# A change to a kernel

A Trainium2 kernel in Tile for eight cores. Each change is traced through the code before it is run; then its result is given, and at the end why.

## The inputs

From the reference program:

~~~python
D_MODEL = 2048
BATCH = 1
SEQ = 256
DEPTH = 2
CHUNK = 64
N_MIXERS = 2
N_A = (DEPTH + N_MIXERS - 1) // N_MIXERS
N_B = DEPTH // N_MIXERS
NORM_EPS = 1e-6
SGU_BLOCK = 128
SGU_WIDTH = 2 * D_MODEL
SGU_GROUPS = 16
SGU_GROUP_DIM = SGU_WIDTH // SGU_GROUPS
MLA_HEADS = 16
Q_LORA_RANK = 448
KV_LORA_RANK = 512
QK_NOPE_DIM = 128
QK_ROPE_DIM = 64
V_HEAD_DIM = 128
MLA_WIDTH = MLA_HEADS * V_HEAD_DIM
ROPE_THETA = 10000.0
Q_BLOCK = 128
kernel_name = "hybrid_sgu_mla_adaln_sandwich"
_drawn_inputs = setup_float32
def setup_float32(seed: int = 0) -> dict:
    key = jax.random.key(0)
    ks = jax.random.split(key, 17)
    f32 = jnp.float32
    D = D_MODEL
    def nrm(k, shape, s):
        return jax.random.normal(k, shape, f32) * s
    def gain(k, shape):
        return 1.0 + 0.05 * jax.random.normal(k, shape, f32)
    mla_in_cols = Q_LORA_RANK + KV_LORA_RANK + QK_ROPE_DIM + MLA_WIDTH
    return {
        'x': nrm(ks[0], (BATCH, SEQ, D), 1.0),
        'c': nrm(ks[1], (BATCH, D), 1.0),
        'ada_w': nrm(ks[2], (DEPTH, D, 3 * D), 0.5 * D ** -0.5),
        'ada_b': nrm(ks[3], (DEPTH, 3 * D), 0.01),
        'pre_g': gain(ks[4], (DEPTH, D)),
        'post_g': gain(ks[5], (DEPTH, D)),
        'sgu_w_in': nrm(ks[6], (N_A, D, 3 * SGU_WIDTH), D ** -0.5),
        'sgu_norm_g': gain(ks[7], (N_A, SGU_WIDTH)),
        'sgu_w_s': nrm(ks[8], (N_A, SGU_GROUPS, SGU_BLOCK, SGU_BLOCK), SGU_BLOCK ** -0.5),
        'sgu_b_s': gain(ks[9], (N_A, SGU_GROUPS, SGU_BLOCK)),
        'sgu_w_out': nrm(ks[10], (N_A, SGU_WIDTH, D), SGU_WIDTH ** -0.5),
        'mla_w_in': nrm(ks[11], (N_B, D, mla_in_cols), D ** -0.5),
        'mla_q_norm_g': gain(ks[12], (N_B, Q_LORA_RANK)),
        'mla_kv_norm_g': gain(ks[13], (N_B, KV_LORA_RANK)),
        'mla_w_uq': nrm(ks[14], (N_B, Q_LORA_RANK, MLA_HEADS * (QK_NOPE_DIM + QK_ROPE_DIM)), Q_LORA_RANK ** -0.5),
        'mla_w_ukv': nrm(ks[15], (N_B, KV_LORA_RANK, MLA_HEADS * (QK_NOPE_DIM + V_HEAD_DIM)), KV_LORA_RANK ** -0.5),
        'mla_w_out': nrm(ks[16], (N_B, MLA_WIDTH, D), MLA_WIDTH ** -0.5),
    }
def setup_float32(seed=0):
    import zlib
    import numpy as np
    out = dict(_drawn_inputs(seed))
    spreads = {}
    factors = {'ada_b': 3.098,
     'sgu_norm_g': 5.971,
     'sgu_b_s': 4.974,
     'mla_q_norm_g': 8.0,
     'mla_kv_norm_g': 3.875}
    for name, (base, spread) in spreads.items():
        noise = np.random.default_rng([zlib.crc32(name.encode()), seed]).standard_normal(out[name].shape)
        drawn = base * np.exp(spread * noise) if base else spread * noise
        out[name] = __import__('jax').numpy.asarray(drawn.astype(out[name].dtype))
    for name, factor in factors.items():
        out[name] = (out[name] * factor).astype(out[name].dtype)
    return out
def setup_inputs():
    return {k: jnp.asarray(v).astype(jnp.bfloat16) for k, v in setup_float32(0).items()}
~~~

## The kernel

This version passes the check below.

~~~python
from concourse.replica_groups import get_cc_xor_peer_info
import numpy as np
import ml_dtypes
import concourse.bass as bass
from concourse import mybir
from concourse.masks import make_identity
BF = mybir.dt.bfloat16
F32 = mybir.dt.float32
ALU = mybir.AluOpType
ACTF = mybir.ActivationFunctionType
AX = mybir.AxisListType
ALL8 = ("core_a", "core_b", "hbm")
EPS = 1e-6
SYNC = mybir.DependencyInfo(mybir.DependencyClass.Sync, mybir.DependencyReason.DATA)
GROUP = [list(range(8))]
def input_shard_spec():
    return {
        "sgu_norm_g": (None, ALL8),
        "sgu_w_s": (None, ALL8, None, None),
        "sgu_b_s": (None, ALL8, None),
        "sgu_w_out": (None, ALL8, None),
        "mla_w_uq": (None, None, ALL8),
        "mla_w_ukv": (None, None, ALL8),
        "mla_w_out": (None, None, ALL8),
    }
def rope_tables():
    inv = 10000.0 ** (-np.arange(0, 64, 2, dtype=np.float32) / 64.0)
    ang = np.arange(256, dtype=np.float32)[None, :] * inv[:, None]
    cos, sin = np.cos(ang), np.sin(ang)
    eye = np.eye(32)
    spread = [np.concatenate([eye] * 4, 1), np.concatenate([-eye, eye, -eye, eye], 1)]
    return np.concatenate([cos, sin, *spread], 1).astype(ml_dtypes.bfloat16)
def core_tables():
    t = np.zeros((128, 8, 10), np.float32)
    p = np.arange(128)
    for r in range(8):
        q = (r < 3) | ((r == 3) & (p < 64))
        k = ((r == 3) & (p >= 64)) | ((r > 3) & (r < 7)) | ((r == 7) & (p < 64))
        t[:, r, 0], t[:, r, 1] = q, k
        t[:, r, 2 + r] = np.where(q, 192.0 ** -0.5, 1.0)
    return t.reshape(128, 80)
def token_tables():
    return np.eye(128, dtype=np.float32).astype(ml_dtypes.bfloat16)
def row_tables():
    t = np.zeros((16, 131), np.float32)
    t[1::2, 0:128] = 1
    t[0::2, 128] = 1
    t[1::2, 129] = 1
    t[0, 130], t[1, 130] = 1 / 448, 1 / 512
    return t
def kernel(tc, ins, outs):
    nc = tc.nc
    ET = mybir.EngineType
    with tc.manual_schedule(engines={ET.SP, ET.Pool, ET.PE, ET.DVE, ET.Activation}):
        with tc.sbuf_pool(name="sb", bufs=1) as sb, tc.psum_pool(name="pp", bufs=8) as pp:
            body(tc, nc, ins, outs[0], sb, pp)
def body(tc, nc, ins, out, sb, pp):
    dve, act, gp, pe, sp = nc.vector, nc.scalar, nc.gpsimd, nc.tensor, nc.sync
    def ps(shape, dt=F32):
        return pp.tile(shape, dt, name="ps", tag="ps")
    def T(shape, dt, name, tag=None, bufs=None):
        return sb.tile(shape, dt, name=name, tag=tag or name, **({"bufs": bufs} if bufs else {}))
    def after(a, b):
        tc.add_manual_dep(a.ins, b.ins.name, SYNC, reason="pace loads behind exchanges")
    pm0 = T([128, 4], F32, "pm0"); mg0 = T([128, 8, 4], F32, "mg0")
    pmA = T([128, 2], F32, "pmA"); mgA = T([128, 8, 2], F32, "mgA")
    pmS = T([128, 2], F32, "pmS"); mgS = T([128, 8, 2], F32, "mgS")
    pmH = T([128, 2], F32, "pmH"); mgH = T([128, 8, 2], F32, "mgH")
    r1a = [T([128, 8, 16], F32, "r1a%d" % b) for b in range(2)]
    st = T([128, 4], F32, "st"); sta = T([128, 8, 4], F32, "sta")
    rv = [[T([128, 8, 128], BF, "rv%d%d" % (b, h)) for h in range(2)] for b in range(2)]
    h2o = [T([128, 256], BF, "h2o%d" % b) for b in range(2)]
    h2x = T([128, 9, 256], BF, "h2x")
    h2a = [h2x[:, 0:8], T([128, 8, 256], BF, "h2a1")]
    cqo = [T([128, 128], BF, "cqo%d" % b) for b in range(2)]
    cqa = [T([128, 8, 128], BF, "cqa%d" % b) for b in range(2)]
    ko = [T([2, 256], BF, "ko%d" % b) for b in range(2)]
    ka = [T([16, 256], BF, "ka%d" % b) for b in range(2)]
    oo = [[T([128, 128], BF, "oo%d%d" % (b, h)) for h in range(2)] for b in range(2)]
    oa = [[T([128, 8, 128], BF, "oa%d%d" % (b, h)) for h in range(2)] for b in range(2)]
    x1a = T([128, 4, 8, 128], BF, "x1a")
    x1h = [x1a[:, e] for e in range(4)]
    yo = [[T([128, 128], BF, "yo%d%d" % (b, e)) for e in range(2)] for b in range(2)]
    ya = [T([128, 2, 8, 128], BF, "ya%d" % b) for b in range(2)]
    yh = [[ya[b][:, e] for e in range(2)] for b in range(2)]
    so = [T([128, 2], F32, "so%d" % b) for b in range(2)]
    sa = [T([128, 8, 2], F32, "sa%d" % b) for b in range(2)]
    shared = [mg0, mgA, mgS, mgH, *r1a, sta, *rv[0], *rv[1], *h2a, *cqa, *ka, *oa[0], *oa[1], *sa]
    for t in ya:
        dve.memset(t[:], 0.0)
    cc_cm = tc.collective(replica_groups=GROUP, shared_outs=[t[:] for t in shared + ya + [x1a]], sems=len(shared) + 8)
    cc = cc_cm.__enter__()
    sem_of = {id(t): s for t, s in zip(shared + yh[0] + yh[1] + x1h, cc.sems)}
    def gather(dst, src, pattern="R p f -> S p R f", sizes=None):
        ap = dst if isinstance(dst, bass.AP) else dst[:]
        n = cc.remote_dma_broadcast_einops(ap, src, remote_sem=sem_of[id(dst)], repeat=pattern, sizes=sizes)
        cc.wait_inc(sem_of[id(dst)], n, acquire=[ap])
    def to_first(dst, src, slot=lambda ap, r: ap[:, r]):
        ap = dst if isinstance(dst, bass.AP) else dst[:]
        sem = sem_of[id(dst)]
        for arm in tc.SwitchCoreId([mybir.EngineType.Pool], n=128):
            r = arm.logical % 8
            peers = [get_cc_xor_peer_info(arm.logical ^ k, r ^ k, node_id_4=arm.node_id_4) for k in range(8)]
            me = peers[0]
            cc.remote_dma(slot(ap, r), src, remote_sem=sem, pid=me.peer_pid, routing_id=me.peer_routing_id, dma_engine_mask=me.peer_dma_mask)
            if r == 0:
                cc.wait_inc(sem, sum(p.peer_dma_mask.bit_count() for p in peers), acquire=[ap])
    def a2a(dst, src):
        n = cc.remote_dma_broadcast_einops(dst[:], src, remote_sem=sem_of[id(dst)], rearrange="R P S F -> S P R F")
        cc.wait_inc(sem_of[id(dst)], n, acquire=[dst[:]])
    xt = T([128, 2, 2048], BF, "xt", tag="xt")
    xv = ins["x"][0].rearrange("(b t) d -> t b d", b=2)
    for b in range(2):
        sp.dma_start(out=xt[:, b], in_=xv[:, b])
    ctr = T([16, 128], BF, "ctr")
    act.dma_start(out=ctr[:], in_=ins["c"].rearrange("o (j p) -> (o j) p", p=128))
    act.preload_act_table_set("gelu_and_others")
    pid = sp.partition_id()
    loads = []
    def load(out_, in_, gate=None, depth=3):
        d = sp.dma_start(out=out_, in_=in_)
        if len(loads) >= depth:
            after(d, loads[-depth])
        if gate is not None:
            after(d, gate)
        loads.append(d)
        return d
    sel = T([128, 16], BF, "sel")
    sp.dma_start(out=sel[:], in_=nc.inline_tensor(token_tables(), name="tok_tab")[:, bass.ds(pid * 16, 16)])
    ident = T([128, 128], BF, "ident")
    make_identity(nc, ident[:])
    ad_src = [ins["ada_w"][i].rearrange("(j p) (q c) -> p j q c", p=128, q=3) for i in range(2)]
    ada0 = []
    prr = T([24, 128], BF, "prr")
    for q in range(4):
        t = T([128, 4, 2, 256], BF, "ada0_%d" % q, tag="ada", bufs=6)
        for e in range(2):
            load(t[:, :, e], ad_src[0][:, 4 * q:4 * q + 4, e, bass.ds(pid * 256, 256)], depth=8)
        ada0.append(t)
    pid_p = gp.partition_id()
    for e in range(2):
        gp.dma_start(out=prr[6 * e:6 * e + 6], in_=ins["ada_b"].rearrange("l (q c) -> (l q) c", q=3)[:, bass.ds(pid_p * 256 + e * 128, 128)])
    for i, n in enumerate(("pre_g", "post_g")):
        for e in range(2):
            gp.dma_start(out=prr[12 + 4 * i + 2 * e:14 + 4 * i + 2 * e], in_=ins[n][:, bass.ds(pid_p * 256 + e * 128, 128)])
    gp.dma_start(out=prr[20:24], in_=ins["sgu_norm_g"].rearrange("l (r p) -> (l r) p", p=128))
    nhalf = T([128, 2], F32, "nhalf")
    gp.memset(nhalf[:], -0.5)
    ones = T([128, 128], BF, "ones")
    gp.memset(ones[:], 1.0)
    epc = T([128, 1], F32, "epc")
    gp.memset(epc[:], EPS)
    ctp = ps([128, 1024], BF)
    pe.transpose(ctp[:, 0:16], ctr[:], ident[0:16, 0:16])
    cond = T([128, 16], BF, "cond")
    cth = T([128, 16], F32, "cth")
    chf = T([128, 16], F32, "chf")
    act.activation(cth[:], ctp[:, 0:16], ACTF.Tanh, scale=0.5)
    dve.tensor_scalar(chf[:], ctp[:, 0:16], 0.5, None, ALU.mult)
    dve.scalar_tensor_tensor(cond[:], cth[:], 1.0, chf[:], ALU.add, ALU.mult)
    ssq = T([128, 4], F32, "ssq")
    scr = T([128, 2048], BF, "scr")
    rsx = T([128, 2], F32, "rsx")
    xn = T([128, 2, 2048], BF, "xn", tag="xn")
    def x_sq(b):
        act.activation(scr[:, 0:1024], xt[:, b, 0:1024], ACTF.Square, accum_out=ssq[:, 2 * b:2 * b + 1])
        dve.scalar_tensor_tensor(scr[:, 1024:2048], xt[:, b, 1024:2048], 1.0, xt[:, b, 1024:2048], ALU.mult, ALU.mult, accum_out=ssq[:, 2 * b + 1:2 * b + 2])
    def x_rs(b):
        dve.tensor_tensor(rsx[:, b:b + 1], ssq[:, 2 * b:2 * b + 1], ssq[:, 2 * b + 1:2 * b + 2], ALU.add)
        dve.tensor_scalar(rsx[:, b:b + 1], rsx[:, b:b + 1], 1.0 / 2048, EPS, ALU.mult, ALU.add)
        gp.tensor_tensor(rsx[:, b:b + 1], rsx[:, b:b + 1], nhalf[:, 0:1], ALU.pow)
    def x_nm(b):
        dve.tensor_scalar(xn[:, b], xt[:, b], rsx[:, b:b + 1], None, ALU.mult)
    x_sq(0); x_rs(0); x_sq(1); x_nm(0); x_rs(1); x_nm(1)
    pt = ps([128, 1024], BF)
    pa = ps([128, 4])
    warm = ps([128, 512])
    hps = [ps([128, 4, 256], BF) for _ in range(4)]
    def x_tr(b, j0, j1):
        for j in range(j0, j1):
            pe.transpose(hps[j // 4][:, j % 4, b * 128:(b + 1) * 128], xn[:, b, j * 128:(j + 1) * 128], ident[:])
    def ada_mv(q):
        for jj in range(4):
            j = 4 * q + jj
            for e in range(4):
                last = pe.matmul(pa[:, e:e + 1], lhsT=ada0[q][:, jj, e // 2, (e % 2) * 128:(e % 2) * 128 + 128], rhs=cond[:, j:j + 1], start=(j == 0 and e == 0), stop=(j == 15 and e == 3))
        return last
    xoT = T([128, 2, 16, 16], BF, "xoT")
    pxo = ps([128, 2, 16, 16])
    def x_own(b):
        for j in range(16):
            pe.matmul(pxo[:, b, j], lhsT=xt[:, b, j * 128:(j + 1) * 128], rhs=sel[:], start=True, stop=True)
    x_own(0); x_own(1)
    act.activation(xoT[:], pxo[:], ACTF.Copy)
    ada_mv(0)
    x_tr(0, 0, 16)
    ada_mv(1)
    x_tr(1, 0, 8)
    ada_mv(2)
    par = T([128, 24], F32, "par")
    pe.transpose(pt[:, 0:24], prr[:], ident[0:24, 0:24])
    dve.tensor_copy(par[:], pt[:, 0:24])
    bia = par[:, 0:12].rearrange("p (e l q) -> p l q e", e=2, l=2)
    gns = par[:, 12:20].rearrange("p (n e l) -> p n l e", n=2, e=2)
    sgn = par[:, 20:24]
    for l in range(2):
        dve.tensor_scalar(bia[:, l, 1], bia[:, l, 1], 1.0, None, ALU.add)
    mod0_ready = ada_mv(3)
    dve.tensor_tensor(pm0[:].rearrange("p (q e) -> p q e", q=2), pa[:].rearrange("p (q e) -> p q e", q=2), bia[:, 0, 0:2], ALU.add)
    dve.tensor_tensor(pm0[:, 2:4], pm0[:, 2:4], gns[:, 0, 0], ALU.mult)
    gather(mg0, pm0[:])
    x_tr(1, 8, 16)
    def keep_warm(n):
        for i in range(n):
            pe.matmul(warm[:], lhsT=ident[:], rhs=xn[:, 0, 0:512], start=(i == 0), stop=(i == n - 1))
    keep_warm(2)
    wv_src = ins["sgu_w_in"][0].rearrange("(j p) c -> p j c", p=128)
    win = [T([128, 16, 512], BF, "win%d" % i) for i in range(3)]
    def load_win(i, q, gate=None):
        load(win[i][:, 4 * q:4 * q + 4], wv_src[:, 4 * q:4 * q + 4, bass.ds(pid * 512 + i * 4096, 512)], gate)
    load_win(1, 0)
    wsr = T([128, 2, 128], BF, "wsr")
    bsb = T([128, 2, 128], BF, "bsb")
    sp.dma_start(out=wsr[:], in_=ins["sgu_w_s"][0].rearrange("g t s -> t g s"))
    sp.dma_start(out=bsb[:].rearrange("p g t -> p (g t)"), in_=ins["sgu_b_s"].rearrange("o g t -> o (g t)").broadcast_to([128, 256]))
    load_win(1, 1, mod0_ready)
    load_win(1, 2)
    load_win(1, 3)
    for q in range(4):
        load_win(0, q)
    for q in range(4):
        load_win(2, q)
    ctab = T([128, 10], F32, "ctab")
    sp.dma_start(out=ctab[:], in_=nc.inline_tensor(core_tables(), name="core_tab")[:, bass.ds(pid * 10, 10)])
    rtabs = T([32, 768], BF, "rtabs")
    sp.dma_start(out=rtabs[:], in_=nc.inline_tensor(rope_tables(), name="rope_tab")[:])
    rtab = T([16, 131], F32, "rtab")
    sp.dma_start(out=rtab[:], in_=nc.inline_tensor(row_tables(), name="row_tab")[:])
    wo = T([128, 4, 2048], BF, "wo")
    wo_src = ins["sgu_w_out"][0].rearrange("(c p) d -> p c d", p=128)
    for q in range(4):
        load(wo[:, q], wo_src[:, q])
    adr = {}
    def load_adr(n, gate=None):
        l, q = [(0, 2), (1, 0), (1, 1), (1, 2)][n]
        for e in range(2):
            adr[n, e] = T([128, 8, 256], BF, "adr%d%d" % (n, e), tag="ada", bufs=6)
            load(adr[n, e][:], ad_src[l][:, 8 * e:8 * e + 8, q, bass.ds(pid * 256, 256)], gate if e == (n == 1) else None, depth=(3, 3, 3, 5)[n])
    for n in (0, 2):
        load_adr(n)
    rtb = T([16, 130], BF, "rtb")
    pe_dup = T([128, 128], BF, "pe_dup")
    pe_swp = T([128, 128], BF, "pe_swp")
    gp.memset(pe_dup[0:64], 0.0)
    gp.memset(pe_swp[0:64], 0.0)
    for h in range(2):
        o = 64 * h
        gp.tensor_copy(pe_dup[64:128, o:o + 64], ident[64:128, 64:128])
        gp.tensor_copy(pe_swp[64:128, o:o + 32], ident[64:128, 96:128])
        gp.tensor_copy(pe_swp[64:128, o + 32:o + 64], ident[64:128, 64:96])
    qr = T([128, 2, 256], BF, "qr")
    kr = T([128, 2, 256], BF, "kr")
    gp.memset(qr[:], 0.0)
    gp.memset(kr[:], 0.0)
    for h in range(2):
        for b in range(2):
            m = 64 * (1 - h) + 32 * b
            gp.memset(qr[m:m + 1, h, 128 * b:128 * b + 64], 1.0)
            gp.memset(kr[m:m + 1, h, 128 * b + 64:128 * b + 128], -1e30)
    gcr = T([8, 128], BF, "gcr")
    gp.memset(gcr[:], 1.0)
    gq, gk = ins["mla_q_norm_g"], ins["mla_kv_norm_g"]
    gp.dma_start(out=gcr[0:3], in_=gq[:, 0:384].rearrange("o (s p) -> (o s) p", p=128))
    gp.dma_start(out=gcr[3:4, 0:64], in_=gq[:, 384:448])
    gp.dma_start(out=gcr[3:4, 64:128], in_=gk[:, 0:64])
    gp.dma_start(out=gcr[4:7], in_=gk[:, 64:448].rearrange("o (s p) -> (o s) p", p=128))
    gp.dma_start(out=gcr[7:8, 0:64], in_=gk[:, 448:512])
    hT = T([128, 16, 256], BF, "hT")
    for j in range(16):
        src = hps[j // 4][:, j % 4, :]
        r, e = j // 2, j % 2
        if j % 2 == 0:
            dve.tensor_scalar(hT[:, j], src, mg0[:, r, 2 + e:3 + e], mg0[:, r, e:e + 1], ALU.mult, ALU.add)
        else:
            act.activation(hT[:, j], src, ACTF.Identity, bias=mg0[:, r, e:e + 1], scale=mg0[:, r, 2 + e:3 + e])
    vps = [ps([128, 512]) for b in range(2)]
    for j in range(16):
        for b in range(2):
            pe.matmul(vps[b][:], lhsT=hT[:, j, b * 128:(b + 1) * 128], rhs=win[1][:, j], start=(j == 0), stop=(j == 15))
    vg = T([128, 2, 512], BF, "vg")
    scv = T([128, 512], BF, "scv")
    for b in range(2):
        act.activation(vg[:, b], vps[b][:], ACTF.Gelu, accum_out=st[:, 2 * b:2 * b + 1])
        dve.scalar_tensor_tensor(scv[:], vg[:, b], 1.0, vg[:, b], ALU.mult, ALU.mult, accum_out=st[:, 2 * b + 1:2 * b + 2])
    gather(sta, st[:])
    wsT = T([128, 2, 128], BF, "wsT")
    def spatial_weights():
        pt = ps([128, 1024], BF)
        for g in range(2):
            pe.transpose(pt[:, g * 128:g * 128 + 128], wsr[:, g], ident[:])
        dve.tensor_copy(wsT[:].rearrange("p g t -> p (g t)"), pt[:, 0:256])
        for g in range(2):
            gp.memset(wsT[64:128, g, 0:64], 0.0)
    ug = T([128, 4, 256], BF, "ug")
    pu = [ps([128, 2, 256]) for _ in range(2)]
    for j in range(16):
        if j == 8:
            spatial_weights()
        for c in range(4):
            pe.matmul(pu[c // 2][:, c % 2], lhsT=win[0][:, j, c * 128:(c + 1) * 128], rhs=hT[:, j], start=(j == 0 and c % 2 == 0), stop=(j == 15 and c % 2 == 1))
    for k in range(2):
        act.activation(ug[:, 2 * k:2 * k + 2], pu[k][:], ACTF.Gelu)
    gsel = T([128, 1], F32, "gsel")
    gsc = T([128, 8], F32, "gsc")
    msk = T([128, 2], BF, "msk")
    lst = T([128, 4], F32, "lst")
    mu2 = T([128, 2], F32, "mu2")
    lr = T([128, 2], F32, "lr")
    lv = lst[:].rearrange("p (b q) -> p b q", q=2)
    dve.tensor_reduce(lst[:], sta[:].rearrange("p s c -> p c s"), AX.X, ALU.add)
    dve.tensor_scalar(lst[:], lst[:], 1.0 / 4096, None, ALU.mult)
    dve.tensor_tensor(mu2[:], lv[:, :, 0], lv[:, :, 0], ALU.mult)
    dve.tensor_tensor(mu2[:], lv[:, :, 1], mu2[:], ALU.subtract)
    dve.tensor_scalar(lr[:], mu2[:], EPS, None, ALU.add)
    gp.tensor_tensor(lr[:], lr[:], nhalf[:], ALU.pow)
    vn = T([128, 2, 512], BF, "vn")
    for b in range(2):
        dve.tensor_scalar(vn[:, b], vg[:, b], lst[:, 2 * b:2 * b + 1], lr[:, b:b + 1], ALU.subtract, ALU.mult)
    def bl(b):
        return slice(128 * b, 128 * b + 128)
    uvm = T([128, 4, 256], BF, "uvm")
    vm = T([128, 4, 128], F32, "vm")
    yT = T([128, 4, 256], BF, "yT")
    zth = T([128, 2, 128], F32, "zth")
    zs = T([128, 2, 128], BF, "zs")
    def z_pair(b, c0):
        p = ps([128, 2, 128])
        for c in range(2):
            for j in range(16):
                pe.matmul(p[:, c], lhsT=win[2][:, j, (c0 + c) * 128:(c0 + c + 1) * 128], rhs=hT[:, j, bl(b)], start=(j == 0), stop=(j == 15))
        return p
    def z_gate(p, b, c0):
        act.activation(zth[:], p[:], ACTF.Tanh, scale=0.5)
        dve.scalar_tensor_tensor(zs[:], zth[:], 1.0, p[:], ALU.add, ALU.mult)
        dve.tensor_tensor(yT[:, c0:c0 + 2, bl(b)], zs[:], uvm[:, c0:c0 + 2, bl(b)], ALU.mult)
    def spatial_mm(b):
        p2 = ps([128, 4, 128])
        for c2 in range(4):
            pe.matmul(p2[:, c2], lhsT=vn[:, b, c2 * 128:(c2 + 1) * 128], rhs=wsT[:, c2 // 2], start=True, stop=True)
        return p2
    def spatial_out(p2, b):
        for c2 in range(4):
            dve.scalar_tensor_tensor(vm[:, c2], p2[:, c2], sgn[:, c2:c2 + 1], bsb[:, c2 // 2], ALU.mult, ALU.add)
        dve.scalar_tensor_tensor(uvm[:, :, bl(b)], ug[:, :, bl(b)], 0.5, vm[:], ALU.mult, ALU.mult)
    ypst = T([128, 2, 8, 16, 16], BF, "ypst", tag="xt")
    def out_mm(p, dt, b, d):
        for c in range(4):
            pe.matmul(p[:, dt], lhsT=wo[:, c, d * 128:(d + 1) * 128], rhs=yT[:, c, bl(b)], start=(c == 0), stop=(c == 3))
    def out_cp(b, d, n, p, eng):
        dst = ypst[:, b, :, d:d + n]
        src = p[:].rearrange("p d (r i) -> p r d i", r=8)
        return dve.tensor_copy(dst, src) if eng == 0 else act.activation(dst, src, ACTF.Copy)
    def out_send(b, h):
        a2a(rv[b][h], ypst[:, b, :, 8 * h:8 * h + 8].rearrange("p r d i -> p r (d i)"))
    def out_q(b, q, eng, split=False):
        n = 2 if split else 4
        for k in range(4 // n):
            p = ps([128, n, 128])
            for dt in range(n):
                out_mm(p, dt, b, 4 * q + n * k + dt)
            r = out_cp(b, 4 * q + n * k, n, p, (eng + k) % 2)
        if q % 2 == 1:
            out_send(b, q // 2)
        return r
    def ada_cols(acc, c0, n, st_, sp_):
        for j in range(16):
            for e in range(2):
                pe.matmul(acc[:, c0 + e:c0 + e + 1], lhsT=adr[n, j // 8][:, j % 8, e * 128:e * 128 + 128], rhs=cond[:, j:j + 1], start=(j == 0 and e == 0 and st_), stop=(j == 15 and e == 1 and sp_))
    host2 = T([128, 8192], BF, "host2", tag="win2")
    sp0 = spatial_mm(0)
    sp1 = spatial_mm(1)
    spatial_out(sp0, 0)
    zp = z_pair(0, 0)
    z_gate(zp, 0, 0)
    zp = z_pair(0, 2)
    z_gate(zp, 0, 2)
    spatial_out(sp1, 1)
    pgc = ps([128, 1024], BF)
    pe.transpose(pgc[:, 0:8], gcr[:], ident[0:8, 0:8])
    zp = z_pair(1, 0)
    z_gate(zp, 1, 0)
    dve.tensor_tensor(gsc[:], pgc[:, 0:8], ctab[:, 2:10], ALU.mult)
    dve.tensor_reduce(gsel[:], gsc[:], AX.X, ALU.add)
    dve.tensor_copy(msk[:], ctab[:, 0:2])
    dve.tensor_copy(rtb[:], rtab[:, 0:130])
    for q in range(4):
        out_q(0, q, q % 2)
    zp = z_pair(1, 2)
    z_gate(zp, 1, 2)
    act.preload_act_table_set("natural_log_exp_and_others")
    prod = [host2[:, 1024 * b:1024 * b + 1024].rearrange("p (j n t) -> p j n t", j=16, n=4) for b in range(2)]
    for b in range(2):
        act.activation(prod[b][:, :, 3], xoT[:, b], ACTF.Square)
    pgA = ps([128, 2])
    ada_cols(pgA, 0, 0, True, True)
    dve.tensor_tensor(pmA[:], pgA[:], bia[:, 0, 2], ALU.add)
    load_adr(1, dve.tensor_tensor(pmA[:], pmA[:], gns[:, 1, 0], ALU.mult))
    gather(mgA, pmA[:])
    gp0 = mgA[:].rearrange("p r e -> p (r e)")
    yg = T([128, 2, 16, 16], BF, "yg")
    x1 = T([128, 16, 32], BF, "x1")
    xA = T([128, 2, 16, 16], BF, "xA")
    r0 = T([128, 2, 16], F32, "r0"); r0b = T([128, 2, 16], BF, "r0b")
    r1 = T([128, 2, 16], F32, "r1")
    s1 = T([128, 2, 16], F32, "s1")
    yps, sumps = {}, {}
    def bc_d(v, n=16):
        return v.unsqueeze(1).broadcast_to([128, n, 16])
    def nrm_sum(b, h):
        yps[b, h] = ps([128, 8, 16])
        for s in range(8):
            pe.matmul(yps[b, h][:].rearrange("p d t -> p (d t)"), lhsT=ident[:], rhs=rv[b][h][:, s], start=(s == 0), stop=(s == 7))
    def nrm_yg(b, h):
        js = slice(8 * h, 8 * h + 8)
        dve.tensor_tensor(yg[:, b, js], yps[b, h][:], gp0[:, js].unsqueeze(2).broadcast_to([128, 8, 16]), ALU.mult)
        act.activation(prod[b][:, js, 0], yps[b, h][:], ACTF.Square)
    def nrm_prod(b, h):
        nrm_yg(b, h)
        nrm_pr(b, h)
    def nrm_pr(b, h):
        js = slice(8 * h, 8 * h + 8)
        dve.tensor_tensor(prod[b][:, js, 1], yg[:, b, js], xoT[:, b, js], ALU.mult)
        act.activation(prod[b][:, js, 2], yg[:, b, js], ACTF.Square)
    def nrm_red(b):
        sumps[b] = ps([128, 4, 16])
        for j in range(16):
            pe.matmul(sumps[b][:], lhsT=ones[:], rhs=prod[b][:, j], start=(j == 0), stop=(j == 15))
    def nrm_r0(b):
        sm_ = sumps[b]
        act.activation(r0[:, b], sm_[:, 0], ACTF.Ln, bias=epc[:], scale=1.0 / 2048)
        act.activation(r0b[:, b], r0[:, b], ACTF.Exp, scale=-0.5)
        act.activation(r0[:, b], r0[:, b], ACTF.Exp, scale=-0.5)
    def nrm_s1(b, fill=()):
        sm_ = sumps[b]
        fill = list(fill)
        def step():
            if fill:
                fill.pop(0)()
        dve.tensor_tensor(s1[:, b], sm_[:, 2], r0[:, b], ALU.mult)
        step()
        dve.scalar_tensor_tensor(s1[:, b], sm_[:, 1], 2.0, s1[:, b], ALU.mult, ALU.add)
        step()
        dve.tensor_tensor(s1[:, b], s1[:, b], r0[:, b], ALU.mult)
        step()
        dve.tensor_tensor(s1[:, b], s1[:, b], sm_[:, 3], ALU.add)
        step()
        dve.tensor_scalar(s1[:, b], s1[:, b], 0.0, None, ALU.max)
        while fill:
            step()
    def nrm_r1(b):
        act.activation(r1[:, b], s1[:, b], ACTF.Ln, bias=epc[:], scale=1.0 / 2048)
        act.activation(r1[:, b], r1[:, b], ACTF.Exp, scale=-0.5)
        gather(r1a[b], r1[:, b])
    def nrm_x1(b):
        x1v = x1[:, :, 16 * b:16 * b + 16]
        dve.tensor_tensor(xA[:, b], yg[:, b], bc_d(r0b[:, b]), ALU.mult)
        dve.tensor_tensor(x1v, xA[:, b], xoT[:, b], ALU.add)
    scb = T([128, 16, 16], BF, "scb")
    xs = T([128, 16, 16], BF, "xs")
    ys = T([128, 16, 16], BF, "ys")
    gp.memset(h2x[:, 8], 0.0)
    def sc_bcast():
        return mgS[:].unsqueeze(3).broadcast_to([128, 8, 2, 16])
    def by_e(v):
        return v.rearrange("p (r e) i -> p r e i", e=2)
    def x1s_send(b):
        o = h2o[b][:].rearrange("p (d i) -> p d i", i=16)
        if b == 0:
            r = dve.tensor_tensor(by_e(o), by_e(x1[:, :, 0:16]), sc_bcast(), ALU.mult)
        else:
            dve.tensor_tensor(ys[:], ys[:], bc_d(r0b[:, b]), ALU.mult)
            r = dve.tensor_tensor(o, ys[:], xs[:], ALU.add)
        gather(h2a[b], h2o[b][:])
        return r
    def b1_bcast():
        act.activation(by_e(scb[:]), sc_bcast(), ACTF.Copy)
    def b1_scaled_dve():
        return (lambda: dve.tensor_tensor(xs[:], xoT[:, 1], scb[:], ALU.mult),
                lambda: dve.tensor_tensor(ys[:], yg[:, 1], scb[:], ALU.mult))
    halves = {}
    def mod_half_mm(i):
        n = (2, 1)[i - 1]
        halves[i] = ps([128, 2])
        ada_cols(halves[i], 0, n, True, True)
    def mod_half_out(i):
        pm, mg, n = ((pmS, mgS, 2), (pmH, mgH, 1))[i - 1]
        r = dve.tensor_tensor(pm[:], halves[i][:], bia[:, 1, n - 1], ALU.add)
        if n == 2:
            r = dve.tensor_tensor(pm[:], pm[:], gns[:, 0, 1], ALU.mult)
        gather(mg, pm[:])
        return r
    wm_src = ins["mla_w_in"][0].rearrange("(j p) c -> p j c", p=128)
    host0 = T([128, 8192], BF, "host0", tag="win0")
    host1 = T([128, 8192], BF, "host1", tag="win1")
    wc = host0[:, 0:2048].rearrange("p (j c) -> p j c", j=16)
    uq = host0[:, 2048:3584].rearrange("p (s c) -> p s c", s=4)
    ukv = host0[:, 3584:6144].rearrange("p (s c) -> p s c", s=5)
    wz = host1[:, 0:4096].rearrange("p (j c) -> p j c", j=16)
    wout = host1[:, 4096:8192].rearrange("p (j c) -> p j c", j=16)
    rope = host0[:, 6144:6656].rearrange("p (j c) -> p j c", j=2)
    uqs, uks = ins["mla_w_uq"][0], ins["mla_w_ukv"][0]
    wout_src = ins["mla_w_out"][0].rearrange("(j p) c -> p j c", p=128)
    def load_wc(q, gate=None):
        load(wc[:, 4 * q:4 * q + 4], wm_src[:, 4 * q:4 * q + 4, bass.ds(pid * 128, 128)], gate, depth=3)
    def load_wz(q, gate=None):
        load(wz[:, 4 * q:4 * q + 4], wm_src[:, 4 * q:4 * q + 4, bass.ds(pid * 256 + 1024, 256)], gate, depth=3)
    gp.memset(uq[64:128, 3], 0.0)
    gp.memset(ukv[0:64, 0], 0.0)
    gp.memset(ukv[64:128, 4], 0.0)
    nrm_sum(0, 0)
    nrm_prod(0, 0)
    out_q(1, 0, 1)
    out_q(1, 1, 0)
    nrm_sum(0, 1)
    nrm_prod(0, 1)
    out_q(1, 2, 1)
    out_q(1, 3, 1, True)
    for q in range(3):
        load_wc(q)
    mod_half_mm(1)
    load_wc(3, mod_half_out(1))
    load(uq[:, 0:3], uqs[0:384].rearrange("(s p) c -> p s c", p=128), depth=5)
    nrm_red(0)
    nrm_r0(0)
    nrm_sum(1, 0)
    keep_warm(1)
    nrm_sum(1, 1)
    nrm_x1(0)
    b1_bcast()
    mod_half_mm(2)
    keep_warm(1)
    gates = []
    nrm_s1(0, [lambda: nrm_yg(1, 0), lambda: gates.append(x1s_send(0)), lambda: nrm_pr(1, 0), lambda: nrm_yg(1, 1), lambda: nrm_pr(1, 1)])
    load(ukv[64:128, 0], uks[0:64], gates[0], depth=5)
    load(ukv[0:64, 4], uks[448:512], depth=5)
    load(uq[0:64, 3], uqs[384:448], depth=5)
    load(ukv[:, 1], uks[64:192], depth=5)
    mod_half_out(2)
    nrm_r1(0)
    xs_, ys_ = b1_scaled_dve()
    xs_()
    ys_()
    nrm_red(1)
    keep_warm(2)
    prope = ps([128, 2, 256])
    for k in range(2):
        pe.matmul(prope[:, k], lhsT=rtabs[:, 512 + 128 * k:640 + 128 * k], rhs=rtabs[:, 256 * k:256 * k + 256], start=True, stop=True)
    nrm_r0(1)
    act.activation(rope, prope[:], ACTF.Copy)
    gate = x1s_send(1)
    dve.tensor_copy(h2x[:, 8].rearrange("p (r e i) -> p r e i", e=2, i=16)[:, :, :, 0], mgH[:])
    load(ukv[:, 2:4], uks[192:448].rearrange("(s p) c -> p s c", p=128), gate, depth=5)
    wqr = host2[:, 2048:2560].rearrange("p (s h c) -> p s h c", s=4, h=2)
    wqs = host2[:, 2560:3072].rearrange("p (s h c) -> p s h c", s=4, h=2)
    uqv = uq.rearrange("p s (h c) -> p s h c", h=2)
    sqo = T([128, 2, 128], BF, "sqo")
    def h2s(j):
        return h2x[:].rearrange("p r (d i) -> p d r i", i=16)[:, j]
    def h2v(b, j):
        return h2a[b][:].rearrange("p r (d i) -> p d r i", i=16)[:, j]
    cc_ = T([128, 4], F32, "cc_")
    cin = T([128, 2, 128], F32, "cin")
    def shift_c():
        p = ps([128, 1])
        for j in range(16):
            pe.matmul(p[:], lhsT=wc[:, j], rhs=h2x[:, 8, 16 * j:16 * j + 1], start=(j == 0), stop=(j == 15))
        return (lambda: dve.tensor_copy(cc_[:, 2:3], p[:]),
                lambda: dve.tensor_tensor(cc_[:, 3:4], cc_[:, 2:3], gsel[:], ALU.mult))
    def r1row(b):
        return r1a[b][:].rearrange("p r i -> p (r i)")
    def mla_in(b):
        p = ps([128, 128])
        for j in range(16):
            pe.matmul(p[:], lhsT=wc[:, j], rhs=h2v(b, j), start=(j == 0), stop=(j == 15))
        return p
    def mla_cin(b, p):
        dve.tensor_tensor(cin[:, b], p[:], r1row(b), ALU.mult)
    def mla_c(b):
        r = act.activation(cqo[b][:], cin[:, b], ACTF.Identity, bias=cc_[:, 3:4], scale=gsel[:])
        act.activation(sqo[:, b], cin[:, b], ACTF.Square, bias=cc_[:, 2:3])
        gather(cqa[b], cqo[b][:])
        return r
    def mla_ssq(b):
        pkr = ps([2, 128])
        pe.matmul(pkr[:], lhsT=msk[:], rhs=sqo[:, b], start=True, stop=True)
        dve.tensor_scalar(ko[b][:, 0:128], pkr[:], rtab[0:2, 130:131], None, ALU.mult)
        r = dve.scalar_tensor_tensor(ko[b][:, 128:256], pkr[:], rtab[0:2, 130:131], ko[b][:, 0:128], ALU.mult, ALU.subtract)
        gather(ka[b], ko[b][:], "R p f -> S (R p) f")
        return r
    x1o = T([128, 512], BF, "x1o", tag="scr")
    def x1_rows():
        pt = ps([128, 512], BF)
        for j in range(16):
            g = j // 4
            pe.transpose(pt[32 * g:32 * g + 32, (j % 4) * 128:(j % 4 + 1) * 128], x1[:, j], ident[:])
        return pt
    def x1_send(e):
        gather(x1h[e], x1o[:, 128 * e:128 * e + 128], "R (q i) f -> S (R i) q f", dict(q=8))
    QK, KV = range(4), range(5)
    qn = host0[:, 6656:7168].rearrange("p (h t) -> p h t", h=2)
    kn = host0[:, 7168:7680].rearrange("p (h t) -> p h t", h=2)
    vv = host0[:, 7680:8192].rearrange("p (k c) -> p k c", k=2)
    tq = T([128, 2, 4, 128], BF, "tq")
    rk = T([128, 2, 130], F32, "rk")
    def rt(b, w):
        return rk[:, b, 128 + w:129 + w]
    def k_up(b):
        c = cqa[b]
        pk_ = ps([128, 2, 128])
        for i, w in enumerate((pe_dup, pe_swp)):
            pe.matmul(pk_[:, i], lhsT=w[:], rhs=c[:, 7], start=True, stop=True)
        pkn = ps([128, 2, 128])
        for h in range(2):
            for s in KV:
                pe.matmul(pkn[:, h], lhsT=ukv[:, s, h * 256:h * 256 + 128], rhs=c[:, s + 3], start=(s == 0), stop=(s == 4))
        return pk_, pkn
    def k_rope(b, pk_):
        dve.tensor_tensor(tq[:, b, 2:4], pk_[:], rope[:, :, bl(b)], ALU.mult)
        for h in range(2):
            hs = slice(64 * h, 64 * h + 64)
            dve.tensor_tensor(kr[hs, h, bl(b)], tq[hs, b, 2], tq[hs, b, 3], ALU.add)
    def k_rk(b, pkn):
        prk = ps([128, 130])
        for k in range(2):
            pe.matmul(prk[:, 0:128], lhsT=rtb[:, 0:128], rhs=ka[b][:, 128 * k:128 * k + 128], start=(k == 0), stop=(k == 1))
        for k in range(2):
            pe.matmul(prk[:, 128:130], lhsT=ka[b][:, 128 * k:128 * k + 128], rhs=rtb[:, 128:130], start=(k == 0), stop=(k == 1))
        act.activation(rk[:, b], prk[:], ACTF.Ln, bias=epc[:])
        act.activation(rk[:, b], rk[:, b], ACTF.Exp, scale=-0.5)
    def k_n(b, pkn):
        dve.tensor_tensor(kn[:, :, bl(b)], pkn[:], rk[:, b, 0:128].unsqueeze(1).broadcast_to([128, 2, 128]), ALU.mult)
    def q_up(b):
        c = cqa[b]
        pr_ = ps([128, 2, 128])
        for i, w in enumerate((wqr, wqs)):
            for s in QK:
                pe.matmul(pr_[:, i], lhsT=w[:, s].rearrange("p h c -> p (h c)"), rhs=c[:, s], start=(s == 0), stop=(s == 3))
        pq = ps([128, 2, 128])
        for h in range(2):
            for s in QK:
                pe.matmul(pq[:, h], lhsT=uq[:, s, h * 192:h * 192 + 128], rhs=c[:, s], start=(s == 0), stop=(s == 3))
        dve.tensor_tensor(tq[:, b, 0:2], pr_[:], rope[:, :, bl(b)], ALU.mult)
        for h in range(2):
            hs = slice(64 * h, 64 * h + 64)
            dve.tensor_tensor(qr[hs, h, bl(b)], tq[hs, b, 0], tq[hs, b, 1], ALU.add)
        act.activation(qn[:, :, bl(b)], pq[:], ACTF.Copy)
    def v_mm(b):
        c = cqa[b]
        pv = ps([128, 256])
        for s in KV:
            pe.matmul(pv[:], lhsT=c[:, s + 3], rhs=ukv[:, s].rearrange("p (h e c) -> p h e c", h=2, e=2)[:, :, 1], start=(s == 0), stop=(s == 4))
        return pv
    def v_cp(b, pv):
        act.activation(vv[:, b], pv[:], ACTF.Copy, scale=rt(b, 1))
    mx = T([128, 4], F32, "mx"); sm = T([128, 4], F32, "sm")
    sz = T([128, 2, 2, 128], BF, "sz")
    mth = T([128, 2, 2, 128], F32, "mth", tag="vm")
    scp, pzs, pts, pos = {}, {}, {}, {}
    def i_of(b, h):
        return 2 * b + h
    def pr_of(b, h):
        return host2[:, 4608 + 256 * i_of(b, h):4608 + 256 * i_of(b, h) + 128 * (b + 1)]
    def prT_of(b, h):
        return host2[:, 5632 + 256 * i_of(b, h):5632 + 256 * i_of(b, h) + 128 * (b + 1)]
    def score(b, h):
        nk = 128 * (b + 1)
        p = ps([128, 256])
        pe.matmul(p[:, 0:nk], lhsT=qn[:, h, bl(b)], rhs=kn[:, h, 0:nk], start=True, stop=False)
        pe.matmul(p[:, 0:nk], lhsT=qr[:, h, bl(b)], rhs=kr[:, h, 0:nk], start=False, stop=True)
        scp[b, h] = p
    def soft_exp(b, h):
        i, nk = i_of(b, h), 128 * (b + 1)
        dve.tensor_reduce(mx[:, i:i + 1], scp[b, h][:, 0:nk], AX.X, ALU.max, negate=True)
        dve.tensor_tensor(mx[:, i:i + 1], mx[:, i:i + 1], rt(b, 0), ALU.mult)
        act.activation(pr_of(b, h), scp[b, h][:, 0:nk], ACTF.Exp, bias=mx[:, i:i + 1], scale=rt(b, 0), accum_out=sm[:, i:i + 1])
    def soft_nrm(b, h):
        i = i_of(b, h)
        soft_rcp(b, h)
        soft_mul(b, h)
    def soft_rcp(b, h):
        i = i_of(b, h)
        dve.reciprocal(sm[:, i:i + 1], sm[:, i:i + 1])
    def soft_mul(b, h):
        i = i_of(b, h)
        dve.tensor_scalar(pr_of(b, h), pr_of(b, h), sm[:, i:i + 1], None, ALU.mult)
    def p_tr(b, h):
        pt = ps([128, 1024], BF)
        for kb in range(b + 1):
            pe.transpose(pt[:, 128 * kb:128 * kb + 128], pr_of(b, h)[:, kb * 128:(kb + 1) * 128], ident[:])
        return lambda: dve.tensor_copy(prT_of(b, h), pt[:, 0:128 * (b + 1)])
    def pv_mm(b, h):
        po = ps([128, 128])
        for kb in range(b + 1):
            pe.matmul(po[:], lhsT=vv[:, kb, h * 128:(h + 1) * 128], rhs=prT_of(b, h)[:, 128 * kb:128 * kb + 128], start=(kb == 0), stop=(kb == b))
        pos[b, h] = po
    def o_out(b, h):
        dve.tensor_tensor(oo[b][h][:], pos[b, h][:], sz[:, b, h], ALU.mult)
        gather(oa[b][h], oo[b][h][:])
    def z_up(b, c):
        pzs[b, c] = ps([128, 128 if b else 144])
        for j in range(16):
            pe.matmul(pzs[b, c][:], lhsT=wz[:, j, c * 128:(c + 1) * 128], rhs=h2v(b, j) if b else h2s(j), start=(j == 0), stop=(j == 15))
    zc = T([128, 2, 2, 128], F32, "zc", tag="vn")
    def z_t(b, c):
        dve.tensor_tensor(zc[:, b, c], pzs[b, c][:, 0:128], r1row(b), ALU.mult)
        if b == 0:
            dve.tensor_copy(cc_[:, c:c + 1], pzs[b, c][:, 128:129])
    def z_s(b, c):
        dve.tensor_scalar(zc[:, b, c], zc[:, b, c], cc_[:, c:c + 1], -40.0, ALU.add, ALU.max)
    def z_sig(b, c):
        act.activation(mth[:, b, c], zc[:, b, c], ACTF.Exp, scale=-1.0)
        act.activation(mth[:, b, c], mth[:, b, c], ACTF.Ln, bias=1.0)
        act.activation(mth[:, b, c], mth[:, b, c], ACTF.Exp, scale=-1.0)
    def z_mul(b, c):
        dve.tensor_tensor(sz[:, b, c], zc[:, b, c], mth[:, b, c], ALU.mult)
    yps2 = {}
    sqy = T([128, 512], BF, "sqy", tag="scv")
    gpb = T([128, 256], F32, "gpb")
    def o_proj(b, h):
        if h == 0:
            yps2[b] = [ps([128, 128]) for _ in range(2)]
        for e in range(2):
            for r in range(8):
                pe.matmul(yps2[b][e][:], lhsT=oa[b][h][:, r], rhs=wout[:, 2 * r + h, 128 * e:128 * e + 128], start=(h == 0 and r == 0), stop=(h == 1 and r == 7))
    def y_out(b, fill=None):
        for e in range(2):
            es = slice(128 * e, 128 * e + 128)
            if e == 1 and fill:
                fill()
            def scale():
                dve.tensor_tensor(yo[b][e][:], yps2[b][e][:], gpb[:, es], ALU.mult)
            def square():
                act.activation(sqy[:, 0:128], yps2[b][e][:], ACTF.Square, accum_out=so[b][:, e:e + 1])
            for op in (scale, square) if e == 0 else (square, scale):
                op()
        to_first(yh[b][0], yo[b][0][:])
        gather(sa[b], so[b][:])
        to_first(yh[b][1], yo[b][1][:])
    rf = T([128, 2], F32, "rf")
    fo = T([128, 2, 2048], BF, "fo", tag="xn")
    def final_rf(b):
        dve.tensor_reduce(rf[:, b:b + 1], sa[b][:].rearrange("p r o -> p (r o)"), AX.X, ALU.add)
        act.activation(rf[:, b:b + 1], rf[:, b:b + 1], ACTF.Ln, bias=epc[:], scale=1.0 / 2048)
        act.activation(rf[:, b:b + 1], rf[:, b:b + 1], ACTF.Exp, scale=-0.5)
    def final_scale(b, q):
        dve.tensor_scalar(fo[:, b, 512 * q:512 * q + 512].rearrange("p (r e c) -> p r e c", r=2, e=2), ya[b][:, :, 2 * q:2 * q + 2].rearrange("p e r c -> p r e c"), rf[:, b:b + 1], None, ALU.mult)
    def final(b):
        def v(t):
            return t.rearrange("p (r e c) -> p r e c", r=2, e=2)
        def w(t):
            return t.rearrange("p (h c) -> p h c", h=4)
        dst = [fo[:, b, 512 * q:512 * q + 512] for q in range(4)]
        res = [x1a[:, :, 2 * q + b] for q in range(4)]
        srcs = [ya[b][:, :, 2 * q:2 * q + 2].rearrange("p e r c -> p r e c") for q in range(4)]
        def scale(q):
            act.activation(v(dst[q]), srcs[q], ACTF.Copy, scale=rf[:, b:b + 1])
        def add(q, eng=dve):
            eng.tensor_tensor(w(dst[q]), w(dst[q]), res[q], ALU.add)
        def store(q, eng):
            eng.dma_start(out=out[0, b * 128:(b + 1) * 128, 512 * q:512 * q + 512], in_=dst[q])
        scale(1)
        scale(3)
        if b == 0:
            add(0)
            store(0, sp)
            final_scale(0, 2)
            final_rf(1)
            add(2)
            store(2, sp)
            add(3)
            add(1, gp)
            store(3, sp)
            store(1, sp)
        else:
            final_scale(1, 0)
            final_scale(1, 2)
            add(0)
            store(0, sp)
            add(2)
            store(2, act)
            add(3)
            add(1, gp)
            store(3, sp)
            store(1, act)
    p0 = mla_in(0)
    sc_ = shift_c()
    keep_warm(3)
    nrm_s1(1, [lambda: None, lambda: None, lambda: mla_cin(0, p0), *sc_])
    nrm_r1(1)
    gate = mla_c(0)
    load_wz(0, gate)
    nrm_x1(1)
    dve.tensor_copy(wqr, uqv[:, :, :, 128:192])
    dve.tensor_copy(wqs[:, :, :, 0:32], uqv[:, :, :, 160:192])
    dve.tensor_copy(wqs[:, :, :, 32:64], uqv[:, :, :, 128:160])
    p1 = mla_in(1)
    px1 = x1_rows()
    mla_cin(1, p1)
    gate = mla_c(1)
    act.activation(x1o[:], px1[:], ACTF.Copy)
    mla_ssq(0)
    pk0, pkn = k_up(0)
    mla_ssq(1)
    k_rope(0, pk0)
    for q in range(1, 4):
        load_wz(q, gate if q == 1 else None)
    for q in range(4):
        load(wout[:, 4 * q:4 * q + 4], wout_src[:, 4 * q:4 * q + 4], depth=5)
    load_adr(3)
    q_up(0)
    k_rk(0, pkn)
    k_n(0, pkn)
    pk1, pkn1 = k_up(1)
    k_rope(1, pk1)
    v_cp(0, v_mm(0))
    k_rk(1, pkn1)
    q_up(1)
    k_n(1, pkn1)
    score(0, 0); score(0, 1)
    v1 = v_mm(1)
    soft_exp(0, 0); soft_exp(0, 1)
    score(1, 0); score(1, 1)
    soft_exp(1, 0); soft_exp(1, 1)
    v_cp(1, v1)
    hold = T([128, 2], F32, "hold")
    gp.tensor_copy(hold[:], wout[:, 12, 0:2])
    for e in range(3):
        x1_send(e)
    z_up(0, 0); z_up(0, 1)
    soft_nrm(0, 0); soft_nrm(0, 1)
    soft_nrm(1, 0)
    z_t(0, 0)
    soft_rcp(1, 1)
    z_s(0, 0)
    z_sig(0, 0)
    soft_mul(1, 1)
    c0, c1 = p_tr(0, 0), p_tr(0, 1)
    z_t(0, 1)
    c0()
    z_s(0, 1)
    z_sig(0, 1)
    c1()
    z_up(1, 0)
    pv_mm(0, 0); pv_mm(0, 1)
    z_mul(0, 0)
    z_t(1, 0)
    o_out(0, 0)
    z_s(1, 0)
    z_sig(1, 0)
    z_mul(0, 1)
    o_out(0, 1)
    x1_send(3)
    z_up(1, 1)
    z_t(1, 1)
    c0, c1 = p_tr(1, 0), p_tr(1, 1)
    c0()
    z_s(1, 1)
    z_sig(1, 1)
    c1()
    pg = ps([128, 2])
    ada_cols(pg, 0, 3, True, True)
    gpo = T([128, 2], F32, "gpo")
    gd = T([128, 2, 128], BF, "gd")
    pv_mm(1, 0); pv_mm(1, 1)
    z_mul(1, 0)
    dve.tensor_tensor(gpo[:], pg[:], bia[:, 1, 2], ALU.add)
    o_out(1, 0)
    dve.tensor_tensor(gpo[:], gpo[:], gns[:, 1, 1], ALU.mult)
    dve.tensor_scalar(gd[:, 0], ident[:], gpo[:, 0:1], None, ALU.mult)
    z_mul(1, 1)
    dve.tensor_scalar(gd[:, 1], ident[:], gpo[:, 1:2], None, ALU.mult)
    o_out(1, 1)
    o_proj(0, 0)
    p = ps([128, 256])
    for q in range(2):
        pe.matmul(p[:, q * 128:(q + 1) * 128], lhsT=ones[:], rhs=gd[:, q], start=True, stop=True)
    dve.tensor_copy(gpb[:], p[:])
    o_proj(0, 1)
    y_out(0)
    o_proj(1, 0); o_proj(1, 1)
    final_rf(0)
    y_out(1, lambda: final_scale(0, 0))
    final(0)
    final(1)
    cc_cm.__exit__(None, None, None)
~~~

## The check

Each version is built for the chip and then run in the instruction-level simulator with its race detector on. The run must end, and the outputs must be finite and agree with the reference within bounds. A version can fail by a data race, a semaphore race, a deadlock, NaN or inf, wrong values, a read of memory that it has not written, or a refusal by the build. The simulator fills memory that was never written with NaN and refuses most reads of bytes that still belong to an earlier tile. Tile gives a tile its slot at its first write; tiles of one tag take their slots in the order in which the code first writes them, while other ready work may be reordered; a deadlock over slots is found when the kernel is built.

## Change 1, to the kernel above

~~~diff
--- before.py
+++ after.py
@@ -86,11 +86,10 @@
     so = [T([128, 2], F32, "so%d" % b) for b in range(2)]
     sa = [T([128, 8, 2], F32, "sa%d" % b) for b in range(2)]
     shared = [mg0, mgA, mgS, mgH, *r1a, sta, *rv[0], *rv[1], *h2a, *cqa, *ka, *oa[0], *oa[1], *sa]
-    for t in ya:
-        dve.memset(t[:], 0.0)
-    cc_cm = tc.collective(replica_groups=GROUP, shared_outs=[t[:] for t in shared + ya + [x1a]], sems=len(shared) + 8)
+    cc_cm = tc.collective(replica_groups=GROUP, shared_outs=[t[:] for t in shared + ya + [x1a]], sems=len(shared) + 16)
     cc = cc_cm.__enter__()
     sem_of = {id(t): s for t, s in zip(shared + yh[0] + yh[1] + x1h, cc.sems)}
+    sent_of = {id(t): s for t, s in zip(yh[0] + yh[1] + x1h, cc.sems[len(shared) + 8:])}
     def gather(dst, src, pattern="R p f -> S p R f", sizes=None):
         ap = dst if isinstance(dst, bass.AP) else dst[:]
         n = cc.remote_dma_broadcast_einops(ap, src, remote_sem=sem_of[id(dst)], repeat=pattern, sizes=sizes)
@@ -102,7 +101,8 @@
             r = arm.logical % 8
             peers = [get_cc_xor_peer_info(arm.logical ^ k, r ^ k, node_id_4=arm.node_id_4) for k in range(8)]
             me = peers[0]
-            cc.remote_dma(slot(ap, r), src, remote_sem=sem, pid=me.peer_pid, routing_id=me.peer_routing_id, dma_engine_mask=me.peer_dma_mask)
+            cc.remote_dma(slot(ap, r), src, remote_sem=sem, pid=me.peer_pid, routing_id=me.peer_routing_id, dma_engine_mask=me.peer_dma_mask, local_sem=sent_of[id(dst)])
+            cc.wait_inc(sent_of[id(dst)], me.peer_dma_mask.bit_count(), acquire_for_writing=[src])
             if r == 0:
                 cc.wait_inc(sem, sum(p.peer_dma_mask.bit_count() for p in peers), acquire=[ap])
     def a2a(dst, src):
@@ -578,6 +578,8 @@
                 lambda: dve.tensor_tensor(cc_[:, 3:4], cc_[:, 2:3], gsel[:], ALU.mult))
     def r1row(b):
         return r1a[b][:].rearrange("p r i -> p (r i)")
+    for t in ya:
+        gp.memset(t[:], 0.0)
     def mla_in(b):
         p = ps([128, 128])
         for j in range(16):
~~~

### Trace

1. The hunks in order.
   - Setup: `dve.memset(t[:], 0.0)` over `ya[0]` and `ya[1]` goes. `sems` becomes `len(shared) + 16`. `sent_of` maps the eight slices in `yh[0] + yh[1] + x1h` to semaphores.
   - `to_first`: `local_sem=sent_of[id(dst)]` is added, and each arm gains a wait on it with `acquire_for_writing=[src]`.
   - Before `mla_in`: `gp.memset(t[:], 0.0)` for both `ya`, now on Pool and inside the collective.

2. Semaphore count and mapping. `shared` holds 4 (`mg0, mgA, mgS, mgH`) + 2 `r1a` + 1 `sta` + 4 `rv` + 2 `h2a` + 2 `cqa` + 2 `ka` + 4 `oa` + 2 `sa` = 23. The first map uses 23 + 4 + 4 = 31 semaphores, indices 0..30. The slice `cc.sems[31:]` of 39 gives indices 31..38, eight for eight names. The sets are disjoint. `yh` and `x1h` keep their APs alive, so each `id` stays unique, and `to_first(yh[b][e], ...)` passes the same objects. Four of the new semaphores, those of `x1h`, are never used. 39 is far from the core's 256.

3. Does the new wait match its increments? Each `sent_of` semaphore has one send per core: `yh[0][0]`, `yh[0][1]`, `yh[1][0]`, `yh[1][1]`, one `to_first` call each. The awaited number is `me.peer_dma_mask.bit_count()`, for the same mask as is given to that send. Core 0 sums the same bit counts over eight peers for the remote semaphore, so one increment per masked engine is the unit this code already uses. No second send shares the semaphore, so no other increment can meet the wait.

4. Can the wait hang? In arm r = 0 the order is send, wait for own send, wait for all eight arrivals. In arms r = 1..7 it is send and wait for own send. A send needs `yo[b][e]`, made by DVE from `yps2`, and waits for nothing later on Pool. Core 0's wait for arrivals needs the peers' `y_out`, which needs core 0's `oa[b][h]` gathers; those precede `y_out` on Pool. No cycle closes. `src` is an SBUF tile written once, so acquiring it for writing blocks no later writer.

5. Who writes `ya` before it is read? On core 0, eight arrivals fill `ap[:, r]`, r = 0..7, for each e. To cores 1..7 nobody sends, yet `final` reads `ya[b]`, so zeros must come from the memset. `gp.memset` covers the whole [128, 2, 8, 128] BF tile, 4096 bytes per partition, ahead of `final_scale` in the code. Pool may write SBUF. The readers on DVE and ACT depend on it through the tile, so NaN does not remain.

6. The sharper question: may a peer's write to core 0's `ya` meet core 0's own memset? The old memset stood before `cc_cm.__enter__()`; the new one does not. A peer sends `yh[0][0]` after `y_out(0)`, which reads `yps2[0]`, accumulated from `oa[0][h][:, r]` for all r, including r = 0. That slice comes from core 0's `gather(oa[0][h], ...)`. Core 0 traces that gather long after the memsets; `gather(cqa[0])`, `ka`, `oa` all lie between. For b = 1 the chain runs through `oa[1]`. So every peer write follows a core 0 send that sits behind the memset.

7. Is that send after the memset's completion? The Trainium skill's GPSIMD page says consecutive Pool instructions are no barrier between the Q7 cores, though each core starts the next after finishing its share. Between memset and send stand `gp.tensor_copy(hold[:], ...)`, many sends and cross-core round trips. No printed line makes another engine wait for the memset before the `oa` send. The order rests on Pool's FIFO and the chain of step 6. How the collective treats a local write to a `shared_outs` tile is not printed.

8. Neighbours on Pool. Before the memsets is the `h2o[1]` gather, after them `gather(r1a[1])`. The memsets delay Pool, costing time only. Removing the DVE memsets removes no wait used by others, for nothing but `ya` was touched.

9. Weighing. Counts, lifetimes, coverage and progress hold. The riskiest access is the late memset of `ya` on core 0 against remote writes; `gather(oa[b][h], oo[b][h][:])`, behind it on Pool and needed by each peer's `o_proj`, orders them. If completion is held apart from that FIFO, a data race is the failure. The forecast is a pass, with modest confidence.

Verdict before the run: it passes the check (chance of passing: 57 in 100).

### Result

The version failed with a data race.

~~~text
concourse.bass_interp.WorkerRaceCondition: Worker process crashed during simulation: 1 (exit code 1)
Worker 1 raised bass_rust.RaceCondition: Multi-core race on ya0_143: prior op issued by core 0, current op issued by core 0 (detected on core 0)
WRITE(ya0_143) without proper synchronization with prior op WRITE(ya0_143) which is core 0 Pool instruction #51, but this WRITE is only synchronized with core 0 Pool instructions through #50.
Prior Instruction I-1185 :  PL Memset wait:S[Pool_88]>=33 out=[dt.bfloat16@ya0_143_set:[[2048, 128], [1, 2048]]] mode=Const constant=0  update:S[Pool_88]++1 layer=timed_kernel
Current Instruction I-1691 :  PL RemoteDMAHostgenTriggerAnt wait:S[monotonic_255]>=R[Pool_monotonic_255_cnt] out=[dt.bfloat16@ya0_143_set:[[2048, 128], [1, 128]]] in=[dt.bfloat16@yo00_139_set:[[128, 128], [1, 128]]] local_sem_update=SyncUpdate(sync_type='semaphore', id=132, ant_name='collective_31_88', update_mode='sem-add-imm', update_value=16, update_reg=None) dma_engine_masks=[65535] alu_ops=[0] n_srcs=[1] n_dsts=[1] dst_core_ids=[4] dst_routing_ids=[0] dst_write_sems=[124] dst_write_sem_names=['collective_23_88'] src_core_ids=[256] src_read_sems=[256] src_read_sem_names=['']  layer=timed_k [cut]
Prior Instruction Traceback:
File "kernel.py", line 56, in kernel
body(tc, nc, ins, outs[0], sb, pp)
File "kernel.py", line 582, in body
gp.memset(t[:], 0.0)
Current Instruction Traceback:
File "kernel.py", line 56, in kernel
body(tc, nc, ins, outs[0], sb, pp)
File "kernel.py", line 891, in body
y_out(0)
File "kernel.py", line 748, in y_out
to_first(yh[b][0], yo[b][0][:])
~~~

## Trying a fix

Step 7 found it: nothing waits for the memset's completion. Pool #51 is the memset of `ya[0]`; core 0's own `to_first` write, synchronized through #50, misses it. Zeroing before the `ukv` memsets puts both under waits PE already needs, also covering `ya[1]` and peers.

~~~diff
--- before.py
+++ after.py
@@ -515,4 +515,6 @@
     def load_wz(q, gate=None):
         load(wz[:, 4 * q:4 * q + 4], wm_src[:, 4 * q:4 * q + 4, bass.ds(pid * 256 + 1024, 256)], gate, depth=3)
+    for t in ya:
+        gp.memset(t[:], 0.0)
     gp.memset(uq[64:128, 3], 0.0)
     gp.memset(ukv[0:64, 0], 0.0)
@@ -579,6 +581,4 @@
     def r1row(b):
         return r1a[b][:].rearrange("p r i -> p (r i)")
-    for t in ya:
-        gp.memset(t[:], 0.0)
     def mla_in(b):
         p = ps([128, 128])
~~~

`k_up(0)` reads the zeroed parts of `ukv`, so PE waits for a Pool count that now lies beyond both `ya` memsets. Scores, `oo`, the `oa` gathers and `yo` follow, hence every core's send to core 0 and every read in `final`. No buffer or semaphore is added. The remaining risks are that the detector does not carry this chain across cores, or that a fault in the new local waits was hidden; both seem smaller than the chance of a pass. Chance of passing: 82 in 100.

The patched version passed the check.

The pass confirms that zeroing on Pool, inside the collective and ahead of the `ukv` memsets, leaves no reported race; the patched version was not run on a chip. It does not show which wait carries the order, nor either hunk alone. The patch cures the fault and keeps both the move to Pool and the new source waits. It gives up only the late position before `mla_in`. By the code, PE's reads of `ukv` can carry the order, and so can DVE's copies out of `uq[64:128, 3]`, which Pool also zeroes behind `ya`. The try's words that nothing waits for the memset's completion hold only up to the send: the reads of `ya` in `final` wait for it later.

## Why change 1 failed

The deciding rule comes from the message: a place behind the memset on Pool's queue is not counted as a wait for its completion when a send, which DMA performs, writes the same bytes. Before the change the zeros were written by DVE ahead of `cc_cm.__enter__()`, and later DVE results feed the sends; that either carried the completion is likely. On a chip the order would probably hold through distance alone; the fault reported is the missing wait.

The trace in hindsight. Step 7 found the missing wait, then let the order rest "on Pool's FIFO and the chain of step 6". The Trainium skill's GPSIMD page, cited in that step, says that completion gates what waits on the instruction's semaphore; the start order of a queue is no completion. Step 9 repeated that the `oa` gather orders the accesses, named the data race as the alternative and still forecast a pass.

Step 6 asked only about peers' writes after core 0's sends. The reported pair is core 0's own arm r = 0, sending to itself, although steps 4 and 5 both counted that arm. Of the removed DVE memsets, step 8 asked only whether others used their waits, not what had ordered them before the sends. The move also took the zeroing off an engine whose later results feed the sends.

The patched version keeps the zeroing on Pool, so the engine was not the fault in itself: at the late place no Pool result that another engine needs before the send followed the memsets, while at the earlier place the zeroed parts of `ukv`, which PE reads, do.

Step 4 treated the `cc.wait_inc` calls as executed in Pool order. By default they only declare a count and hold no engine; the conclusion of no hang stands.

To carry over. When an initialising write to a remote-DMA destination moves onto Pool, which triggers the sends, look for a wait that covers that write's completion before the first send into those bytes, the core's send to itself included; queue order on Pool did not satisfy the detector here.
